# A change to a kernel

A Trainium2 kernel in raw Bass. Each change is traced through the code before it is run; then its result is given, and at the end why.

## The inputs

From the reference program:

~~~python
D_MODEL = 1024
BATCH = 1
SEQ = 256
DEPTH = 1
PLE_DIM = 256
MIX_WIDTH = D_MODEL
HG_WIDTH = D_MODEL // 2
HG_HEADS = 4
HG_DK = HG_WIDTH // HG_HEADS
HG_DV = HG_WIDTH // HG_HEADS
HG_CHUNK = 64
SB_WIDTH = MIX_WIDTH - HG_WIDTH
SB_HEADS = 8
SB_DH = SB_WIDTH // SB_HEADS
SB_BLOCK = 128
D_FF = -(-8 * D_MODEL // (3 * 256)) * 256
IN_COLS = 4 * HG_WIDTH + 3 * SB_WIDTH
EPS = 1e-6
D_MIX = D_MODEL
D_LRU = D_MIX // 2
LRU_HEADS = 8
LRU_HEAD_DIM = D_LRU // LRU_HEADS
CONV_WIDTH = 4
LRU_C = 8.0
D_GLA = D_MIX - D_LRU
GLA_HEADS = 4
GLA_DV = D_GLA // GLA_HEADS
GLA_DK = GLA_DV // 2
GLA_GATE_RANK = 16
GLA_GATE_NORM = 16.0
GLA_CHUNK = 64
N_GROUPS = 4
EXPERTS_PER_GROUP = 8
N_EXPERTS = N_GROUPS * EXPERTS_PER_GROUP
TOP_K = 2
D_EXPERT = D_MODEL // 2
MOE_BLOCK = 256
D_IN_PROJ = 2 * D_LRU + 2 * GLA_HEADS * GLA_DK + 2 * D_GLA + GLA_GATE_RANK
_drawn_inputs = setup_inputs
def setup_inputs(seed=0):
    out = dict(first_inputs(seed))
    for name, value in second_inputs(seed + 1).items():
        if name != "x":
            out[name + "_2"] = value
    return out
def setup_inputs(seed=0):
    import zlib
    import numpy as np
    out = dict(_drawn_inputs(seed))
    spreads = {}
    factors = {'conv_b_2': 3.393,
     'lru_br_2': 23.312,
     'lru_bi_2': 7.56,
     'gla_ba_2': 8.0,
     'b_coarse_2': 28.581,
     'b_fine_2': 8.0}
    for name, (base, spread) in spreads.items():
        noise = np.random.default_rng([zlib.crc32(name.encode()), seed]).standard_normal(out[name].shape)
        drawn = base * np.exp(spread * noise) if base else spread * noise
        out[name] = __import__('jax').numpy.asarray(drawn.astype(out[name].dtype))
    for name, factor in factors.items():
        out[name] = (out[name] * factor).astype(out[name].dtype)
    return out
~~~

## The kernel

This version passes the check below. Parts that the changes do not touch are left out, as marked.

~~~python
from contextlib import ExitStack
import concourse.bass as bass
from concourse import mybir
F32 = mybir.dt.float32
F32R = mybir.dt.float32r
I32 = mybir.dt.int32
U32 = mybir.dt.uint32
ALU = mybir.AluOpType
ACT = mybir.ActivationFunctionType
AX = mybir.AxisListType
P = 128
EPS = 1e-6
# ... lines 13 to 15 left out
def build_program(nc, d, out):
    T, D = d["x"].shape[1:]
    KT = D // P
# ... lines 19 to 24 left out
    HT = HW // P
# ... lines 26 to 44 left out
    CH = 2048
    assert (T, D, DE, NE) == (256, 1024, 512, 32) and HW == 512
    ctx = ExitStack()
    with ctx:
# ... lines 49 to 87 left out
        for engine, steps in (
                ("act_a", (("gain_ready", 1), ("x_hi", 8), ("hT_ready", 4), ("vec_ready", 2), ("pT_ready", 1), ("lb_ready", 2),
                           ("csig_ready", 1), ("hg_sig", 4), ("vtok_ready", 4),
                           ("half_kept", 2 * (levels - 1)), ("a_ready", 8),
                           ("pp_out", 4))),
                ("act_b", (("lam", 3), ("glr_out", 1), ("ga", 5), ("ge_ready", 4),
                           ("lgate_out", 8), ("lru_a", 1), ("lru_th", 1), ("gv_out", 2),
# ... lines 95 to 101 stand in the diff
                           ("h3_ready", 4))),
                ("dve_b", (("gs_ready", 1), ("lam_v", 3), ("conv0", 8), ("gs2_ready", 1), ("conv1", 8), ("ls_ready", 1),
                           ("b64_ready", 8), ("b256_ready", 2), ("la_ready", 4), ("gi_ready", 1),
                           ("a2_ready", 1), ("lru_m", 1), ("u_ready", 1), ("lru_h", 4),
                           ("gelu_y", 2), ("og_rinv", 1), ("og_part", 2),
                           ("mx_ready", 3), ("base_zero", 1), ("cm_sum", 1), ("x2_ready", 8), ("lg_out", 2),
                           ("cs_ready", 1), ("a_set", 1), ("dm_ready", 1), ("counts_in", 1),
# ... lines 109 to 125 left out
        def sem(name):
            name, _ = shared.get(name, (name, 0))
            if name not in sems:
                sems[name] = ctx.enter_context(nc.semaphore(name))
            return sems[name]
# ... lines 131 to 134 left out
        Wlo, Wlo_r = with_float32r("Wlo", [P, 6 * CH])
        Whi, Whi_r = with_float32r("Whi", [P, 6 * CH])
        slot = [Wlo[:, i * CH:(i + 1) * CH] for i in range(6)]
        slot += [Whi[:, i * CH:(i + 1) * CH] for i in range(6)]
        slot_r = [Wlo_r[:, i * CH:(i + 1) * CH] for i in range(6)]
        slot_r += [Whi_r[:, i * CH:(i + 1) * CH] for i in range(6)]
        projR, projR_r = with_float32r("projR", [P, (IN1 // P) * T])
        slot_r.append(projR_r[:, 0:CH])
        xs_low = projR
# ... lines 144 to 147 left out
        mixin = sb("mixin", [P, KT * T])
        G4 = sb("G4", [P, HT * T])
        T4, T4_r = with_float32r("T4", [P, HT * T])
# ... lines 151 to 158 left out
        mixT = Whi[:, 5 * CH:6 * CH]
# ... lines 160 to 162 left out
        ones = sb("ones", [P, T])
# ... lines 164 to 191 left out
        bank = [ctx.enter_context(nc.psum_tensor(f"bank{i}", [P, 512], F32)) for i in range(4)]
# ... lines 193 to 206 left out
        crep = sb("crep", [P, KT * 36])
        csil = sb("csil", [P, KT])
        cnow = crep[:, KT * 32:KT * 36]
        def upto(name, value=1):
            _, before = shared.get(name, (name, 0))
            return sem(name), value + before
# ... lines 213 to 215 left out
        SRC_LO, SRC_HI = (0, KT * T), (KT * T, 2 * KT * T)
# ... lines 217 to 287 left out
        def act_source(act, name, src, at, ready):
            for b in range(4):
                ready(b)
                act.activation(tile(R24_r[:, at[0]:at[0] + KT * T], 2 * b, 2), tile(src, 2 * b, 2),
                               ACT.Copy).then_inc(sem(f"{name}_src_hi"), 1)
# ... lines 293 to 299 left out
        def pe_chunk(pe, b, parts, at, name, ready=None, between=None):
            w_hi, w_lo = slot_r[parts[0]], slot_r[parts[1]]
            x_hi, x_lo = (R24_r[:, a:a + KT * T] for a in at)
            def step(t, k, start):
# ... lines 304 to 307 left out
                return pe.matmul(o, w_lo[:, c], tile(x_hi, k), start=False, stop=(k == KT - 1),
                                 skip_group_check=True)
# ... lines 310 to 468 left out
        y_out, scrap = mixin, Whi[:, 0:2 * D]
# ... lines 470 to 494 left out
        Wx += [[w3_gate[:, :], projR[:, 3072:3072 + WSZ], R24[:, 0:WSZ]]]
        MAXWIN = NE + SLOTS // WIN
# ... lines 497 to 500 left out
        tot = {1: T4[:, :]}
# ... lines 502 to 505 left out
        def level_k(li):
            return kd[li % 3] if li else tile(projR, 4, 4)
# ... lines 508 to 514 stand in the diff
                    with e.If(windows > a + 1):
                        with e.Fori(0, 4, 2) as b:
# ... lines 517 to 522 left out
        def gu_bank(w):
            return bank[0 if w is not None else 1]
# ... lines 525 to 535 left out
        ffn_g = d["w_gate_up"][0].rearrange("(k p) n -> p k n", p=P)
        ffn_d = d["w_down"][0].rearrange("(k p) n -> p k n", p=P)
# ... lines 538 to 568 stand in the diff
                sp.dma_start(vrow[VO[name]:VO[name] + n, :], vector_rows(name)
                             ).then_inc(sem("v_in"), 16)
            sp.dma_start(brow[0:6 * KT, :], d["b_ada_2"].rearrange("a (k p) -> (a k) p", p=P)
                         ).then_inc(sem("v_in"), 16)
            for i in range(1, IN1 // 512):
# ... lines 574 to 589 stand in the diff
                             ).then_inc(sem(f"ada_raw{m % 2}"), 16)
            def ffn_load_gate(i):
                if i:
                    sp.wait_ge(*upto("gate_lo", 2 * i))
                sp.dma_start(slot[0].rearrange("p (k n) -> p k n", k=KT),
                             ffn_g[:, :, bass.ds(i * 256, 256)]).then_inc(sem("gate_full"), 16)
            def ffn_load_up(i):
                if i:
                    sp.wait_ge(*upto("up_lo", 2 * i))
                sp.dma_start(slot[1].rearrange("p (k n) -> p k n", k=KT),
                             ffn_g[:, :, bass.ds(i * 256 + D_FF, 256)]).then_inc(sem("up_full"), 16)
            def ffn_load_down(i):
                if i:
                    sp.wait_ge(*upto("down_lo", i))
                sp.dma_start(slot[4].rearrange("p (k n) -> p k n", k=2),
# ... lines 605 to 609 left out
            sp.wait_ge(*upto("wout1_done1", 2))
# ... lines 611 to 628 stand in the diff
            sp.wait_ge(*upto("wout1_lo0", 4))
            sp.wait_ge(*upto("wout1_lo1", 4))
            sp_dense(sp, pgate)
            sp.wait_ge(*upto("gate_lo", 2 * NF))
            sp.wait_ge(*upto("up_lo", 2 * NF))
# ... lines 634 to 649 left out
            sp.wait_ge(*upto("ada_row", ADA_B))
            for n, (b, j) in enumerate(((1, 2), (1, 3), (2, 0), (2, 1))):
                row = slot[9][j * 32:j * 32 + 1, (b - 1) * 512:b * 512]
# ... lines 653 to 727 left out
        def _(pool):
            pool.memset(ones[:, :], 1.0).then_inc(sem("ones_set"), 1)
# ... lines 730 to 831 left out
            pool.wait_ge(*upto("gs2_ready"))
            pool.wait_ge(*upto("mod_ready", ADA_B))
# ... lines 834 to 875 left out
        def _(act):
# ... lines 877 to 881 left out
            act.activation(vec[:, 0:KT], bank[4][:, 0:KT], ACT.Copy).then_inc(sem("gain_ready"), 1)
            act.wait_ge(*upto("gain_ready"))
            for g in range(2):
                for k in range(4 * g, 4 * g + 4):
                    act.wait_ge(*upto("xT_done", k // 2 + 1))
                    act.activation(tile(R24_r, k), bank[XT_BANKS[k // 2]][:, (k % 2) * T:(k % 2 + 1) * T],
                                   ACT.Copy, scale=v("attn_pre_norm", k)).then_inc(sem("x_hi"), 1)
# ... lines 889 to 893 left out
            for b in range(4):
                act.wait_ge(*upto("x_lo", 2 * b + 2))
# ... lines 896 to 903 left out
            act.activation(vec[:, KT:NV], bank[4][:, P + KT:P + NV], ACT.Copy).then_inc(sem("vec_ready"), 1)
# ... lines 905 to 915 left out
            act.activation(pT[:, :], bank[5][:, :], ACT.Copy).then_inc(sem("pT_ready"), 1)
            act.wait_ge(*upto("lbd_ready"))
# ... lines 918 to 934 left out
            act.activation(T4[:, :], tile(projR, 4, 4), ACT.Sigmoid).then_inc(sem("hg_sig"), 1)
            act.activation(S4[:, :], tile(projR, 0, 4), ACT.Sigmoid).then_inc(sem("hg_sig"), 1)
            proj1_hi(4)
            act.wait_ge(*upto("f_ready", 4))
            act.activation(tile(projR, 4, 4), tile(projR, 4, 4), ACT.Sigmoid, scale=-1.0
# ... lines 940 to 942 left out
            act.activation(G4[:, :], tile(projR, 12, 4), ACT.Sigmoid).then_inc(sem("hg_sig"), 1)
# ... lines 944 to 951 left out
                    act.activation(lb_[:, part], zb[:, part], ACT.Abs).then_inc(sem("sp"), 1)
# ... lines 953 to 958 left out
                                       ).then_inc(sem("sp"), 1)
# ... lines 960 to 965 left out
                                       ).then_inc(sem("sp"), 1)
# ... lines 967 to 971 left out
            for li in range(len(ALL_LEVELS) - 1):
# ... lines 973 to 980 left out
                act.activation(blocks(level_q(li + 1), L)[:, :, 0:L],
                               blocks(level_q(li), L)[:, :, 0:L], ACT.Copy
                               ).then_inc(sem("half_kept"), 1)
                act.activation(blocks(level_k(li + 1), L)[:, :, L:2 * L],
                               blocks(level_k(li), L)[:, :, L:2 * L], ACT.Copy
                               ).then_inc(sem("half_kept"), 1)
                if li == 0:
                    soft(1)
# ... lines 989 to 996 stand in the diff
                act.activation(zb[:, h * 384:(h + 1) * 384], zb[:, h * 384:(h + 1) * 384], ACT.Exp
# ... lines 998 to 1001 left out
            for b in range(2):
                act.wait_ge(*upto("hg_mul", b + 1))
                act.activation(tile(R24_r, 2 * b, 2), tile(mixin, 2 * b, 2), ACT.Copy
                               ).then_inc(sem("wout1_src_hi"), 1)
            for b in range(2):
                act.wait_ge(*upto("osb_done", b + 1))
                for m in range(2):
                    k = 2 * b + m
                    act.activation(tile(R24_r, HT + k), bank[2 + b][:, m * T:(m + 1) * T], ACT.Copy,
# ... lines 1011 to 1016 left out
            def gate_up_hi(i, h):
                for name in ("gate", "up"):
                    act.wait_ge(*upto(f"{name}_full", i * 16 + 16))
                    act.activation(gu_part(GU_HI, name, h), gu_raw(name, h), ACT.Copy
# ... lines 1021 to 1035 left out
            for b in range(4):
                act.wait_ge(*upto("h1_ready", b + 1))
                for k in range(2 * b, 2 * b + 2):
                    act.activation(tile(R24_r[:, SRC_HI[0]:SRC_HI[0] + KT * T], k), tile(hT, k), ACT.Copy,
                                   scale=v("ffn_pre_norm", k)).then_inc(sem("ffn_src_hi"), 1)
                act_square(act, "nffn", b, tile(hT, 2 * b, 2), uT)
            def ffn_parts(i, banks=(0, 1), between=None, last=False):
# ... lines 1043 to 1052 left out
                if not last:
# ... lines 1054 to 1056 left out
                    act.activation(slot_r[10], slot[4], ACT.Copy).then_inc(sem("down_hi"), 1)
                else:
                    act.wait_ge(*upto("down_full", i * 16 + 16))
                    act.activation(slot_r[8], slot[4], ACT.Copy).then_inc(sem("down_hi"), 1)
# ... lines 1061 to 1063 left out
                act.activation(T4_r[:, 0:512], bank[2][:, :], ACT.Copy).then_inc(sem("hid_hi"), 1)
# ... lines 1065 to 1069 left out
            with act.Fori(1, NF - 1) as i:
                ffn_parts(i)
            ffn_parts(NF - 1, last=True)
            root_table(act)
            def pp_out(b):
                act.activation(tile(xk, 2 * b, 2), bank[PP_BANKS[b]][:, :], ACT.Copy
                               ).then_inc(sem("pp_out"), 1)
            act.wait_ge(*upto("pp_first"))
            pp_out(0)
# ... lines 1079 to 1088 left out
            act.activation(y_part(0), y_banks(0), ACT.Copy, scale=y_f[:, 0:1]
                           ).then_inc(sem("nfpost_out"), 1)
            y_root(1)
            act.activation(y_part(1, 0, 1), y_banks(1, 0, 1), ACT.Copy, scale=y_f[:, 1:2]
# ... lines 1093 to 1096 left out
            pp_out(1)
            act.wait_ge(*upto("pp_done", 1))
            pp_out(2)
            def gate_out(i, j):
                act.activation(tile(mixT, 4 * i + 2 * j, 2), bank[pgate[5][j]][:, :], ACT.Sigmoid
                               ).then_inc(sem(f"pgate_out{j}"), 1)
            for j in range(2):
                act.wait_ge(*upto(f"pgate_done{j}", 1))
                act_hi(act, pgate, 1, j)
                gate_out(0, j)
# ... lines 1107 to 1112 stand in the diff
            act_hi(act, proj2, 0, 1)
            for b in range(3):
# ... lines 1115 to 1129 left out
            for k in range(KT):
                act.wait_ge(*upto("nmix2_out", k + 1))
                act.activation(tile(R24_r[:, SRC_HI[0]:SRC_HI[0] + KT * T], k), tile(uT, k), ACT.Identity,
# ... lines 1133 to 1140 stand in the diff
                act.activation(tile(projR, 2 * at, 2), bank[j][:, :], func
# ... lines 1142 to 1152 left out
            act.activation(glr[:, :], bank[4][0:GATE_RANK, 0:T], ACT.Copy).then_inc(sem("glr_out"), 1)
# ... lines 1154 to 1174 left out
            for n, (b0, dst, bias) in enumerate(((2, T4, "lru_br_2"), (4, G4, "lru_bi_2"))):
# ... lines 1176 to 1181 left out
            act.activation(A8, T4[:, :], ACT.Exp).then_inc(sem("lru_a"), 1)
            act.wait_ge(*upto("conv1", 8))
            act.activation(th, T4[:, :], ACT.Tanh, scale=-1.0).then_inc(sem("lru_th"), 1)
            proj2_step(6)
            for t in range(TT):
                act.wait_ge(*upto("gv_done", t + 1))
                act.activation(GV[:, t * HW:(t + 1) * HW], bank[4 + t][:, :], ACT.Copy
# ... lines 1189 to 1192 left out
            act.wait_ge(*upto("mod_done", ADA_B))
# ... lines 1194 to 1198 left out
            for b in range(2):
# ... lines 1200 to 1202 left out
                act.activation(tile(XC, 2 * b, 2), bank[2 + b][:, :], ACT.Copy).then_inc(sem("og_out"), 1)
# ... lines 1204 to 1246 left out
            act.activation(gt2band, bank[2][:, 0:256], ACT.Copy).then_inc(sem("gt2_band"), 1)
# ... lines 1248 to 1260 left out
            def expert(i, par):
                windows = act.snap(act_now, min_val=0, max_val=NWIN)
                with act.If(windows > 0):
                    before = act.snap(act_seen, min_val=0, max_val=MAXWIN)
                    def gate(w):
                        act.wait_ge(*upto("gu_done", before + (1 if w is None else w + 1)))
                        act.activation(sil, gu_bank(w)[0:2 * WIN, 0:256], ACT.Silu
                                       ).then_inc(sem("sil"), 1)
                    def down_part(now):
                        act.wait_ge(*upto("ht_done", now))
                        act.activation(
                            hidT.rearrange("p (c s) -> p c s", c=2),
                            bank[2][:, 0:T].rearrange("p (c s) -> p c s", c=2)
                            [:, :, 2 * WIN:P], ACT.Copy).then_inc(sem("ht_out"), 1)
                        act.wait_ge(*upto("y_scaled", now))
                        act.activation(yp_hi, yb, ACT.Copy).then_inc(sem("yp_hi"), 1)
# ... lines 1277 to 1300 left out
            for t in range(TT):
                c = slice(t * D + 512, (t + 1) * D)
                act.activation(y_out[:, c], y_out[:, c], ACT.Copy, scale=rs[:, 22 + t:23 + t]
                               ).then_inc(sem("fin_sc"), 1)
        @block.tensor
        def _(pe):
# ... lines 1307 to 1311 left out
            for b in range(4):
                for k in range(2):
                    for t in range(TT):
                        mm = pe.transpose(bank[XT_BANKS[b]][:, k * T + t * P:k * T + (t + 1) * P],
# ... lines 1316 to 1329 stand in the diff
                pe_chunk(pe, bank[j], proj1[4][2 * j:2 * j + 2], SRC_LO, f"proj1_done{j}")
            def proj1_first(k):
                if k % 4 == 0:
                    pe.wait_ge(*upto("proj1_lo0", k // 4 + 1))
                pe.wait_ge(*upto("x_lo", k + 1))
            pe.wait_ge(*upto("ones_set"))
# ... lines 1336 to 1340 left out
            for k in range(KT):
                if k % 2 == 0:
                    pe.wait_ge(*upto("n1_sq", k // 2 + 1))
                mm = pe.matmul(bank[7][:, 0:T], ones[:, 0:P], tile(mixin, k),
# ... lines 1345 to 1354 left out
            def v_transposes(n, first):
                if n:
                    pe.wait_ge(*upto("vtok_ready", n * TT))
                for t in range(TT):
                    for c in range(4):
                        mm = pe.transpose(bank[2 + t][:, c * P:(c + 1) * P],
                                          half(projR, first + c, t), ident[:, :])
# ... lines 1362 to 1371 left out
                pe.wait_ge(*upto(f"proj1_out{j}", 5))
# ... lines 1373 to 1381 stand in the diff
            for h in range(SB_HEADS):
# ... lines 1383 to 1385 left out
                q, k = tile(projR, 16 + h // 2)[r, :], tile(projR, 20 + h // 2)[r, :]
# ... lines 1387 to 1393 stand in the diff
            for h in range(HG_HEADS):
                for t in range(TT):
                    mm = pe.matmul(bank[2 + h // 2][:, (h % 2) * T + t * P:(h % 2) * T + (t + 1) * P],
                                   half(projR, 4 + h, t), half(projR, h, t), start=True, stop=True)
            mm.then_inc(sem("lv_done"), 1)
            for li, L in enumerate(ALL_LEVELS):
# ... lines 1400 to 1403 left out
                for h in range(HG_HEADS):
                    b = bank[2 * (li % 2) + h // 2]
                    for t in range(TT):
# ... lines 1407 to 1409 left out
                        mm = pe.matmul(b[:, (h % 2) * T + t * P:(h % 2) * T + (t + 1) * P],
                                       level_k(li)[:, h * T + kt * P:h * T + (kt + 1) * P],
# ... lines 1412 to 1419 stand in the diff
                    mm = pe.transpose(bank[ADA_BANK[b]][:, c * P:(c + 1) * P],
                                      mod_row(b)[:, c * P:(c + 1) * P], ident[:, :])
                mm.then_inc(sem("mod_done"), 1)
            pe.wait_ge(*upto("const", 4))
            for h in range(SB_HEADS):
# ... lines 1425 to 1430 left out
                pe.matmul(b[:, P:T], nones[:, :], lm[:, T:T + P], start=True, stop=False)
# ... lines 1432 to 1438 stand in the diff
                o = bank[h // 2][:, (h % 2) * T:(h % 2 + 1) * T]
# ... lines 1440 to 1457 left out
            def wout1_chunk(i, j, first=False):
# ... lines 1459 to 1461 left out
                x_hi, x_lo = (R24_r[:, a:a + KT * T] for a in SRC_LO)
                for part in range(2):
                    for t in range(2):
                        for k in range(part * HT, (part + 1) * HT):
                            if first and t == 0:
# ... lines 1467 to 1470 left out
                            pe.matmul(o, w_hi[:, c], tile(x_lo, k), start=False, stop=False)
# ... lines 1472 to 1493 left out
            def gate_up(i, banks, free=None, ready=None, between=None):
                for h in range(2):
# ... lines 1496 to 1501 left out
                    for k in range(4 * h, 4 * h + 4):
# ... lines 1503 to 1505 left out
                        for t in range(TT):
                            o = bank[banks[t]][:, :]
                            x_hi, x_lo = (half(x, k, t) for x in (ffn_hi, ffn_lo))
# ... lines 1509 to 1522 left out
            def down(i, parts=(10, 11), first=False, last=False):
# ... lines 1524 to 1526 left out
                def products(t, k):
                    x_hi, x_lo = (T4_r[:, a + k * T + t * P:a + k * T + (t + 1) * P] for a in (0, 512))
                    for h in range(2):
                        o = acc[:, 2 * t + h, :]
                        c = slice(k * D + h * 512, k * D + (h + 1) * 512)
                        pe.matmul(o, x_hi, w_hi[:, c], start=(first and k == 0), stop=False,
                                  skip_group_check=True)
                        pe.matmul(o, x_hi, w_lo[:, c], start=False, stop=False, skip_group_check=True)
                        mm = pe.matmul(o, x_lo, w_hi[:, c], start=False, stop=(last and k == 1),
                                       skip_group_check=True)
# ... lines 1537 to 1553 left out
            down(0, first=True)
            hid_transposes(1)
            with pe.Fori(1, NF - 1) as i:
# ... lines 1557 to 1559 left out
            def pp(b):
                for m in range(2):
                    for k in range(PLE // P):
                        mm = pe.matmul(bank[PP_BANKS[b]][:, m * T:(m + 1) * T],
                                       slot[5][:, k * D + (2 * b + m) * P:k * D + (2 * b + m + 1) * P],
# ... lines 1565 to 1567 left out
            pe.wait_ge(*upto("pT_ready"))
            pe.wait_ge(*upto("hid_ready", 2 * NF))
            pp(0).then_inc(sem("pp_first"), 1)
            down(NF - 1, (8, 9), last=True)
# ... lines 1572 to 1584 left out
            pe.wait_ge(*upto("pp_out", 1))
            pp(2).then_inc(sem("pp_done"), 1)
            def pgate_chunk(i, j, ready=None):
                pe.wait_ge(*upto(f"pgate_lo{j}", i * 2 + 2))
                pe.wait_ge(*upto(f"pgate_out{j}", i))
                pe_chunk(pe, bank[pgate[5][j]], pgate[4][2 * j:2 * j + 2], pgate[6], f"pgate_done{j}", ready)
            pgate_chunk(0, 0, lambda k: pe.wait_ge(*upto("pgate_src_lo", k // 2 + 1)))
# ... lines 1592 to 1608 stand in the diff
            def proj2_chunk(c, ready=None):
                i, j = divmod(c, 2)
# ... lines 1611 to 1615 left out
            for b in range(1, ADA_B):
                mod(b)
# ... lines 1618 to 1630 left out
            pe.wait_ge(*upto("conv1", 8))
            pe.wait_ge(*upto("mod_ready", ADA_B))
# ... lines 1633 to 1663 left out
            for t in range(TT):
                for c in range(4):
                    mm = pe.transpose(bank[4 + t][:, c * P:(c + 1) * P], half(projR, 12 + c, t),
# ... lines 1667 to 1695 left out
            def wout2_half(j, ks):
                w_hi, w_lo = (slot_r[n] for n in wout2[4][2 * j:2 * j + 2])
                for t in range(2):
                    for k in ks:
# ... lines 1700 to 1704 left out
                        pe.matmul(o, w_hi[:, c], tile(R24_r, k), start=(k == 0 and t == 0), stop=False,
                                  skip_group_check=True)
                        pe.matmul(o, w_hi[:, c], lo_k, start=False, stop=False, skip_group_check=True)
                        mm = pe.matmul(o, w_lo[:, c], tile(R24_r, k), start=False, stop=(k == KT - 1),
                                       skip_group_check=True)
# ... lines 1710 to 1727 left out
            def token_sums(b):
                for k in range(2 * b, 2 * b + 2):
                    for t in range(TT):
                        mm = pe.matmul(acc[:, b, t * T + (k % 2) * P:t * T + (k % 2 + 1) * P],
                                       half(hT, k, t), ident[:, :],
                                       start=(k % 2 == 0 and t == 0), stop=True,
                                       skip_group_check=True)
# ... lines 1735 to 1802 left out
            def combine(last=None):
                for part in (yp_hi, yp_lo):
                    if last is not None:
                        pe.wait_ge(*upto("yp_hi" if part is yp_hi else "yp_lo", last))
                    for t in range(TT):
                        for g in range(P // WIN):
                            band = slice(g * WIN, (g + 1) * WIN)
                            mm = pe.matmul(bank[4 + g][:, t * 256:(t + 1) * 256],
                                           oh[band, t * P:(t + 1) * P], part[band, :], start=False,
                                           stop=last is not None and t == TT - 1 and part is yp_lo,
                                           skip_group_check=True)
# ... lines 1814 to 1867 left out
            total = pe.snap(pe_seen, min_val=1, max_val=MAXWIN)
            combine(total).then_inc(sem("comb_done"), 1)
        @block.vector
        def _(dve):
            signal_free(dve, "dve")
            dve.wait_ge(*upto("gain_ready"))
            for g in range(2):
                for k in range(4 * g, 4 * g + 4):
                    dve.wait_ge(*upto("x_hi", k // 2 * 2 + 2))
                    dve.scalar_tensor_tensor(
# ... lines 1878 to 1880 left out
                        op0=ALU.mult, op1=ALU.subtract).then_inc(sem("x_lo"), 1)
                c = slice(g * HALF, (g + 1) * HALF)
                dve.wait_ge(*upto("proj1_hi0", g + 1))
                dve.tensor_tensor(slot_r[proj1[4][1]][:, c], slot[proj1[3][0]][:, c],
# ... lines 1885 to 1889 left out
            dve.tensor_tensor(small[:, 0:4], vec[:, g:g + HT], vec[:, g + HT:g + 2 * HT],
                              ALU.subtract).then_inc(sem("lbd_ready"), 1)
# ... lines 1892 to 1894 left out
            def proj1_out(i, j):
                dve.wait_ge(*upto(f"proj1_done{j}", i + 1))
                at = PROJ1_ORDER[i] * 1024 + j * 512
                dve.tensor_tensor(
                    projR[:, at:at + 512].rearrange("p (t n) -> p t n", t=2),
# ... lines 1900 to 1904 left out
                proj1_out(0, j)
# ... lines 1906 to 1916 stand in the diff
                    proj1_out(i - 1, j)
# ... lines 1918 to 1921 left out
            for h in range(HT):
                dve.tensor_scalar(tile(T4, h), tile(T4, h), small[:, 8 + h:9 + h],
                                  small[:, 4 + h:5 + h], ALU.mult, ALU.add
                                  ).then_inc(sem("f_ready"), 1)
# ... lines 1926 to 1928 left out
            dve.tensor_tensor(tile(projR, 0, 4), tile(projR, 0, 4), S4[:, :], ALU.mult
# ... lines 1930 to 1932 left out
            for h in range(HT):
                dve.tensor_scalar(tile(projR, 4 + h), tile(projR, 4 + h), small[:, 8 + h:9 + h], None,
# ... lines 1935 to 1939 left out
            for h in range(HT):
                dve.scalar_tensor_tensor(out=tile(projR, 12 + h), in0=tile(projR, 12 + h),
# ... lines 1942 to 1953 left out
            dve.wait_ge(*upto("f_ready", HT))
# ... lines 1955 to 1995 left out
            dve.tensor_tensor(level_q(0), tile(projR, 0, 4), T4[:, :], ALU.mult
# ... lines 1997 to 2025 left out
            def mod(b):
                dve.wait_ge(*upto("mod_done", b + 1))
                dve.tensor_tensor(
                    modT[:, b * 16:(b + 1) * 16].rearrange("p (j c) -> p j c", c=4),
                    bank[ADA_BANK[b]][:, :].rearrange("p (c j r) -> p j c r", c=4, r=32)[:, :, :, 0],
                    badaT[:, b * 16:(b + 1) * 16].rearrange("p (j c) -> p j c", c=4), ALU.add
# ... lines 2032 to 2038 stand in the diff
            def rinv_of(name):
                return rms_of(name).unsqueeze(1).to_broadcast([P, 2, T])
            dve.wait_ge(*upto("hgate_ready", HT))
            for b in range(2):
                dve.wait_ge(*upto("nhg_sq", b + 1))
                dve.tensor_tensor(tile(mixin, 2 * b, 2), bank[b][:, :], tile(projR, 12 + 2 * b, 2),
                                  ALU.mult).then_inc(sem("hg_mul"), 1)
            for b in range(2):
                dve.wait_ge(*upto("wout1_src_hi", b + 1))
                dve.tensor_tensor(tile(R24_r[:, KT * T:2 * KT * T], 2 * b, 2), tile(mixin, 2 * b, 2),
# ... lines 2049 to 2058 left out
            def lo(raw, hi, dst, name, count):
                dve.wait_ge(*upto(f"{name}_hi", count))
                dve.tensor_tensor(dst, raw, hi.bitcast(F32), ALU.subtract
                                  ).then_inc(sem(f"{name}_lo"), 1)
            def mix_out(c):
# ... lines 2064 to 2072 left out
                dve.tensor_tensor(per_token(T4[:, 0:512]), b, rinv_of("nsb"), ALU.mult
# ... lines 2074 to 2076 left out
                dve.tensor_tensor(tile(mixT, 2 * c, 2), tile(mixT, 2 * c, 2), T4[:, 0:512], ALU.add
# ... lines 2078 to 2098 left out
            def staged(first, second):
                first(0)
                first(1)
                for b in range(2):
                    second(b)
                    first(b + 2)
# ... lines 2105 to 2122 left out
            gate_up_lo("gate", 1, 0)
            gate_up_lo("up", 1, 0)
# ... lines 2125 to 2150 stand in the diff
                    dve.wait_ge(*upto("silu_ready", 2 * i + t + 1))
                    dve.tensor_tensor(S4[:, 512 + t * 256:512 + (t + 1) * 256], S4[:, t * 256:(t + 1) * 256],
                                      bank[banks[t]][:, 256:512], ALU.mult).then_inc(sem("hid_ready"), 1)
# ... lines 2154 to 2167 stand in the diff
                                         op0=ALU.add, op1=ALU.mult).then_inc(sem(ready), 1)
# ... lines 2169 to 2171 left out
            dve.wait_ge(*upto("q_col", 1))
# ... lines 2173 to 2180 stand in the diff
            dve.wait_ge(*upto("lam_v", 1))
            dve.tensor_tensor(lru[:, HT:2 * HT], lru[:, HT:2 * HT], lru[:, 0:HT], ALU.subtract
                              ).then_inc(sem("lam_v"), 1)
            dve.wait_ge(*upto("lam_v", 2))
            dve.tensor_scalar(lru[:, 2 * HT:3 * HT], lru[:, HT:2 * HT], LRU_C, None, ALU.mult
                              ).then_inc(sem("lam_v"), 1)
            for i in range(1, NF):
                ffn_parts(i, last=i == NF - 1)
# ... lines 2189 to 2209 left out
            def h3(b):
                dve.wait_ge(*upto("pp_out", b + 1))
                dve.wait_ge(*upto(f"pgate_out{b % 2}", b // 2 + 1))
# ... lines 2213 to 2220 left out
            h3(1)
# ... lines 2222 to 2227 stand in the diff
            dve.wait_ge(*upto("gs_ready"))
# ... lines 2229 to 2241 left out
            def conv(p):
                dve.wait_ge(*upto(f"proj2_out{p}", 1))
                for k in range(2 * p, 2 * p + 2):
                    dve.tensor_scalar(tile(XC, k), tile(projR, k), v("conv_w_2", 3 * HT + k),
                                      v("conv_b_2", k), ALU.mult, ALU.add).then_inc(sem(f"conv{p}"), 1)
                for sh in range(1, 4):
                    for k in range(2 * p, 2 * p + 2):
                        dve.wait_ge(*upto(f"conv{p}", 2 * (sh - 1) + k % 2 + 1))
                        dve.scalar_tensor_tensor(
                            out=tile(XC, k)[:, sh:T], in0=tile(projR, k)[:, 0:T - sh],
# ... lines 2252 to 2255 left out
            for b in range(1, ADA_B):
                mod(b)
            dve.wait_ge(*upto("mod_ready", ADA_B))
            mod_gain(1, "g_ffn_2", 4 * KT, "gs2_ready")
# ... lines 2260 to 2264 left out
            dve.scalar_tensor_tensor(out=ls, in0=ls, scalar=0.0, in1=lsx[:, 512:1024], op0=ALU.min,
                                     op1=ALU.subtract).then_inc(sem("ls_ready"), 1)
            dve.wait_ge(*upto("ls_ready"))
            dve.wait_ge(*upto("glr_done"))
            for c in range(8):
                dve.tensor_tensor_scan(b64[:, c * 64:(c + 1) * 64], ones[:, 0:64],
                                       ls[:, c * 64:(c + 1) * 64], 0.0, ALU.mult, ALU.add
                                       ).then_inc(sem("b64_ready"), 1)
            for k in range(GLA_QT):
                dve.tensor_tensor_scan(b256[:, k * T:(k + 1) * T], ones[:, 0:T],
# ... lines 2275 to 2319 left out
            dve.wait_ge(*upto("lam_v", 3))
# ... lines 2321 to 2330 left out
            dve.tensor_tensor(T4[:, :], A8, A8, ALU.mult).then_inc(sem("a2_ready"), 1)
# ... lines 2332 to 2426 left out
            def step(ins):
                ins.then_inc(sem("route"), 1)
# ... lines 2429 to 2509 left out
            count = evals[:, 2:3]
            dve.tensor_copy(counts3[:, 0:1], count).then_inc(sem("counts_set"), 1)
# ... lines 2512 to 2666 left out
~~~

## The check

Each version is built for the chip and then run in the instruction-level simulator with its race detector on. The run must end, and the outputs must be finite and agree with the reference within bounds. A version can fail by a data race, a semaphore race, a deadlock, NaN or inf, wrong values, a read of memory that it has not written, or a refusal by the build. The simulator fills memory that was never written with NaN and refuses most reads of bytes that still belong to an earlier tile.

## Change 1, to the kernel above

~~~diff
--- before.py
+++ after.py
@@ -95,7 +95,7 @@
                            ("lru_root", 1), ("gelu_tanh", 2), ("og_out", 2), ("og_sq", 2),
                            ("og_rms", 1), ("ec_ready", 1), ("h2tok", 4),
                            ("e21_ready", 1), ("xs_out", 8), ("fin_sc", 2))),
-                ("dve_a", (("x_lo", 8), ("lbd_ready", 1), ("csil_ready", 1), ("crep_ready", 8), ("f_ready", 4),
+                ("dve_a", (("x_lo", 8), ("lbd_ready", 1), ("csil_ready", 1), ("f_ready", 4),
                            ("q_ready", 1), ("k_ready", 4), ("hgate_ready", 4), ("z_out", 8),
                            ("sx_ready", 8), ("hg_mul", 2), ("mix_out", 4),
                            ("h1_ready", 4), ("ffn_col", 1), ("q_col", 3), ("y_tok", 1), ("h2_ready", 8),
@@ -508,7 +508,7 @@
         def blocks(ap, L):
             return ap.rearrange("p (n l) -> p n l", l=2 * L)
         def mod_row(b):
-            return slot[9][:, (b - 1) * 512:b * 512] if b else mixin[:, 0:512]
+            return slot[9][:, (b - 1) * 512:b * 512] if b else T4[:, 0:512]
         def further_windows(e, windows, window):
             with e.If(windows > 1):
                 with e.Fori(0, NWIN, 4) as a:
@@ -538,31 +538,22 @@
         NF = D_FF // 256
         ada_w = d["w_ada_2"][0].rearrange("(k p) n -> p k n", p=P)
         ADA_B = 6 * D // CH
-        ADA_GROUPS = [(b, k) for b in range(ADA_B) for k in range(KT)]
-        ADA_SLOT = (2, 3, 4, 5, 10, 11, 0, 1)
-        ADA_FIRST = KT
-        ADA_LEVELS = (0, 1, 2, 4, 5, 7)
         ADA_BANK = (6, 2, 3)
-        ADA_REST = [(b, k) for k in range(KT) for b in range(1, ADA_B)]
+        ADA_PIECES = [(b, k) for k in range(KT) for b in range(ADA_B)]
+        ADA_IN = {i: (3 * (i - 1), 3) if i < 5 else (12 + 2 * (i - 5), 2) for i in range(1, NF)}
         ada_raw = [projR[:, 2 * CH:3 * CH], slot[5]]
-        ada_sum = [None, projR[:, 0:CH], projR[:, CH:2 * CH]]
+        ada_sum = [mixin, projR[:, 0:CH], projR[:, CH:2 * CH]]
+        def ada_piece(i, n):
+            first, pieces = ADA_IN.get(i, (0, 0))
+            return first + n if n < pieces else None
         WOUT1_BANKS = ((4, 5), (0, 1))
         PP_BANKS = (0, 1, 0, 1)
         XT_BANKS = (2, 3, 5, 6)
         PROJ1_ORDER = (0, 1, 2, 3, 6, 4, 5)
-        def ada_slot(g):
-            return ADA_SLOT[g]
-        def ada_round(g):
-            return ADA_SLOT[:g + 1].count(ADA_SLOT[g])
         @block.sync
         def _(sp):
             sp.dma_start(x_tok.rearrange("p (t n) -> p t n", t=TT),
                          d["x"][0].rearrange("(t p) n -> p t n", p=P)).then_inc(sem("x_in"), 16)
-            def ada_load(g):
-                b, k = ADA_GROUPS[g]
-                sp.dma_start(slot[ada_slot(g)],
-                             ada_w[:, k, b * CH:(b + 1) * CH]
-                             ).then_inc(sem(f"ada_full{ada_slot(g)}"), 16)
             for j in range(2):
                 sp_load(sp, proj1, 0, j)
             for name, n in VROWS[1:]:
@@ -574,16 +565,13 @@
                 for j in range(2):
                     sp.wait_ge(*upto(f"proj1_lo{j}", i * 2))
                     sp_load(sp, proj1, PROJ1_ORDER[i], j)
-                ada_load(i - 1)
             for j in range(2):
                 sp.wait_ge(*upto(f"proj1_lo{j}", IN1 // 512 * 2))
-            for g in range(6, ADA_FIRST):
-                ada_load(g)
-            sp.wait_ge(*upto("ada_done", 2))
             sp_first(sp, wout1)
-            sp.wait_ge(*upto("ada_done", KT))
-            def ada_rest(m):
-                b, k = ADA_REST[m]
+            def ada_load(m):
+                if m is None or m >= len(ADA_PIECES):
+                    return
+                b, k = ADA_PIECES[m]
                 if m >= 2:
                     sp.wait_ge(*upto("ada_mac", m - 1))
                 sp.dma_start(ada_raw[m % 2], ada_w[:, k, b * CH:(b + 1) * CH]
@@ -611,18 +599,20 @@
             ffn_load_down(0)
             ffn_load_gate(1)
             ffn_load_up(1)
-            ada_rest(0)
-            ada_rest(1)
+            ada_load(0)
+            ada_load(1)
+            def ada_next(i, n):
+                m = ada_piece(i, n)
+                ada_load(None if m is None else m + 2)
             for i in range(NF - 1):
-                if 2 <= 2 * i < len(ADA_REST):
-                    ada_rest(2 * i)
+                ada_next(i, 0)
                 if i + 2 < NF:
                     ffn_load_gate(i + 2)
                     ffn_load_up(i + 2)
-                if 2 <= 2 * i < len(ADA_REST):
-                    ada_rest(2 * i + 1)
+                ada_next(i, 1)
                 ffn_load_down(i + 1)
-            sp.wait_ge(*upto("ada_mac", len(ADA_REST)))
+                ada_next(i, 2)
+            sp.wait_ge(*upto("ada_mac", len(ADA_PIECES)))
             sp.dma_start(slot[5].rearrange("p (k n) -> p k n", k=PLE // P),
                          d["ple_proj"][0].rearrange("(k p) n -> p k n", p=P)
                          ).then_inc(sem("pproj_full"), 16)
@@ -989,8 +979,6 @@
                     soft(2)
                 elif li < 4:
                     soft(li + 2)
-            act.wait_ge(*upto("ada_done", KT))
-            act.activation(mod_row(0), bank[ADA_BANK[0]][:, :], ACT.Copy).then_inc(sem("ada_row"), 1)
             act_first(act, wout1)
             for h in range(SB_HEADS):
                 act.wait_ge(*upto("sx_ready", h + 1))
@@ -1107,6 +1095,10 @@
                 if j == 0:
                     act.wait_ge(*upto("pp_done", 2))
                     pp_out(3)
+            def ada_row(b):
+                act.wait_ge(*upto("ada_summed", b + 1))
+                act.activation(mod_row(b), bank[ADA_BANK[b]][:, :], ACT.Copy).then_inc(sem("ada_row"), 1)
+            ada_row(0)
             act_hi(act, proj2, 0, 0)
             act.wait_ge(*upto("pgate_done0", 2))
             gate_out(1, 0)
@@ -1133,8 +1125,7 @@
                                bias=modT[:, k:k + 1]).then_inc(sem("proj2_src_hi"), 1)
             act.wait_ge(*upto("pgate_lo1", 4))
             for b in range(1, ADA_B):
-                act.wait_ge(*upto("ada_summed", b))
-                act.activation(mod_row(b), bank[ADA_BANK[b]][:, :], ACT.Copy).then_inc(sem("ada_row"), 1)
+                ada_row(b)
             def proj2_out(c):
                 i, j = divmod(c, 2)
                 at, func = PROJ2_ORDER[c], ACT.Silu if PROJ2_ORDER[c] >= 8 else ACT.Copy
@@ -1316,14 +1307,6 @@
                                           x_tok[:, t * D + (2 * b + k) * P:t * D + (2 * b + k + 1) * P],
                                           ident[:, :])
                 mm.then_inc(sem("xT_done"), 1)
-            def ada(g):
-                b, k = ADA_GROUPS[g]
-                pe.wait_ge(*upto(f"ada_full{ada_slot(g)}", 16 * ada_round(g)))
-                for j in range(4):
-                    mm = pe.matmul(bank[ADA_BANK[b]][32 * j:32 * j + 32, :], crep[:, k * 32:(k + 1) * 32],
-                                   slot[ada_slot(g)][:, j * 512:(j + 1) * 512],
-                                   start=(k == 0), stop=(k == KT - 1), skip_group_check=True)
-                mm.then_inc(sem("ada_done"), 1)
             def proj1_chunk(r, j):
                 pe.wait_ge(*upto(f"proj1_lo{j}", r * 2 + 2))
                 pe.wait_ge(*upto(f"proj1_out{j}", r))
@@ -1373,9 +1356,6 @@
             v_transposes(1, 24)
             for j in range(2):
                 proj1_chunk(6, j)
-            pe.wait_ge(*upto("crep_ready", KT))
-            pe.wait_ge(*upto("pT_ready"))
-            ada(0)
             pe.wait_ge(*upto("proj1_out0", IN1 // 512))
             pe.wait_ge(*upto("proj1_out1", IN1 // 512))
             pe.wait_ge(*upto("vtok_ready", 2 * TT))
@@ -1387,7 +1367,6 @@
                 pe.matmul(bank[h % 4][:, 0:256], k[:, 0:P], q[:, 0:T], start=True, stop=True)
                 pe.matmul(bank[h % 4][:, 256:384], k[:, P:T], q[:, P:T], start=True, stop=True
                           ).then_inc(sem("z_done"), 1)
-            ada(1)
             pe.wait_ge(*upto("z_out", SB_HEADS))
             pe.wait_ge(*upto("k_ready", 4))
             pe.wait_ge(*upto("q_ready"))
@@ -1412,8 +1391,6 @@
                                        level_q(li)[:, h * T + qt * P:h * T + (qt + 1) * P],
                                        start=True, stop=True)
                 mm.then_inc(sem("lv_done"), 1)
-                if li in ADA_LEVELS:
-                    ada(2 + ADA_LEVELS.index(li))
             def mod(b):
                 pe.wait_ge(*upto("ada_row", b + 1))
                 for c in range(4):
@@ -1432,7 +1409,6 @@
                 pe.matmul(b[:, P:T], ntri_ge[:, :], lm[:, P:T], start=False, stop=True)
                 pe.matmul(b[:, T:T + P], ntri_ge[:, :], lm[:, T:T + P], start=True, stop=True
                           ).then_inc(sem("sx_done"), 1)
-            mod(0)
             pe.wait_ge(*upto("lv_out", 2 * (len(ALL_LEVELS) + 1)))
             pe.wait_ge(*upto("vtok_ready", 2 * TT))
             for h in range(HG_HEADS):
@@ -1592,17 +1568,21 @@
             pgate_chunk(0, 1)
             pe.wait_ge(*upto("pp_out", 2))
             pp(3).then_inc(sem("pp_done"), 1)
-            pgate_chunk(1, 0)
-            pgate_chunk(1, 1)
-            pe.wait_ge(*upto("pp_out", 4))
-            pe.wait_ge(*upto("ada_mac", len(ADA_REST)))
-            for b in range(1, ADA_B):
-                pe.wait_ge(*upto(f"pgate_out{b - 1}", 2))
+            def ada_total(b):
                 for j in range(4):
                     mm = pe.matmul(bank[ADA_BANK[b]][32 * j:32 * j + 32, :], ones[:, 0:32],
                                    ada_sum[b][:, j * 512:(j + 1) * 512], start=True, stop=True,
                                    skip_group_check=True)
                 mm.then_inc(sem("ada_summed"), 1)
+            pe.wait_ge(*upto("ada_mac", len(ADA_PIECES)))
+            ada_total(0)
+            pgate_chunk(1, 0)
+            mod(0)
+            pgate_chunk(1, 1)
+            pe.wait_ge(*upto("pp_out", 4))
+            for b in range(1, ADA_B):
+                pe.wait_ge(*upto(f"pgate_out{b - 1}", 2))
+                ada_total(b)
             pe_token_norm(pe, "nmix2", xk)
             pe_token_row(pe, "nmix2")
             spare(1, 2)
@@ -1906,11 +1886,6 @@
             dve.wait_ge(*upto("csig_ready"))
             dve.tensor_tensor(csil[:, :], small[:, 16:24], vec[:, VO["c_2"]:VO["c_2"] + KT], ALU.mult
                               ).then_inc(sem("csil_ready"), 1)
-            dve.wait_ge(*upto("csil_ready"))
-            dve.wait_ge(*upto("ones_set"))
-            for k in range(KT):
-                dve.tensor_scalar(crep[:, k * 32:(k + 1) * 32], ones[:, 0:32], csil[:, k:k + 1], None,
-                                  ALU.mult).then_inc(sem("crep_ready"), 1)
             def proj1_both(i):
                 for j in range(2):
                     dve_lo(dve, proj1, i, j)
@@ -2032,7 +2007,6 @@
                 ).then_inc(sem("mod_ready"), 1)
             for h in range(3, SB_HEADS):
                 stick(h)
-            mod(0)
             dve_first(dve, wout1)
             def per_token(ap):
                 return ap.rearrange("p (n t) -> p n t", t=T)
@@ -2125,26 +2099,25 @@
             dve_token_rinv(dve, "nffn")
             dve.wait_ge(*upto("nffn_col"))
             dve.tensor_copy(r_col, token_col("nffn")).then_inc(sem("ffn_col"), 1)
-            def ada_mac(m, a, z):
-                b, k = ADA_REST[m]
-                raw, total, c = ada_raw[m % 2][:, a:z], ada_sum[b][:, a:z], csil[:, k:k + 1]
+            def ada_mac(i, n):
+                m = ada_piece(i, n)
+                if m is None:
+                    return
+                b, k = ADA_PIECES[m]
+                raw, total, c = ada_raw[m % 2], ada_sum[b][:, :], csil[:, k:k + 1]
                 dve.wait_ge(*upto(f"ada_raw{m % 2}", 16 * (m // 2 + 1)))
                 if k == 0:
                     ins = dve.tensor_scalar(total, raw, c, None, ALU.mult)
                 else:
-                    dve.wait_ge(*upto("ada_mac", m - 1))
+                    dve.wait_ge(*upto("ada_mac", m - 2))
                     ins = dve.scalar_tensor_tensor(out=total, in0=raw, scalar=c, in1=total,
                                                    op0=ALU.mult, op1=ALU.add)
-                if z == CH:
-                    ins.then_inc(sem("ada_mac"), 1)
+                ins.then_inc(sem("ada_mac"), 1)
             def ffn_parts(i, banks=(0, 1), last=False):
-                m = 2 * (i - 1)
-                adds = 0 <= m < len(ADA_REST)
                 if i and not last:
                     gate_up_lo("gate", i + 1, 0)
                     gate_up_lo("up", i + 1, 0)
-                if adds:
-                    ada_mac(m, 0, CH)
+                ada_mac(i, 0)
                 if i:
                     dve.wait_ge(*upto("tr_done", i))
                 for t in range(TT):
@@ -2154,14 +2127,14 @@
                 if not last:
                     gate_up_lo("gate", i + 1, 1)
                     gate_up_lo("up", i + 1, 1)
-                if adds:
-                    ada_mac(m + 1, 0, CH)
+                ada_mac(i, 1)
                 if last:
                     lo(slot[4], slot_r[8], slot_r[9], "down", i + 1)
                     dve_lo(dve, pgate, 0, 0)
                 else:
                     lo(slot[4], slot_r[10], slot_r[11], "down", i + 1)
                 lo(bank[2][:, :], T4_r[:, 0:512], T4_r[:, 512:1024], "hid", i + 1)
+                ada_mac(i, 2)
             def mod_gain(n, name, sc, ready):
                 dve.scalar_tensor_tensor(out=gs[:, n * KT:(n + 1) * KT], in0=modT[:, sc:sc + KT],
                                          scalar=1.0, in1=vec[:, VO[name]:VO[name] + KT],
@@ -2173,8 +2146,6 @@
             dve.reciprocal(q_col, q_col).then_inc(sem("q_col"), 1)
             dve.wait_ge(*upto("q_col", 2))
             dve.tensor_scalar(q_col, q_col, EPS, None, ALU.mult).then_inc(sem("q_col"), 1)
-            dve.wait_ge(*upto("mod_ready"))
-            mod_gain(0, "g_mix_2", KT, "gs_ready")
             dve.wait_ge(*upto("lam", 3))
             lam = vec[:, VO["lru_lambda_2"]:VO["lru_lambda_2"] + HT]
             dve.tensor_scalar(lru[:, HT:2 * HT], lam, 0.0, None, ALU.min).then_inc(sem("lam_v"), 1)
@@ -2222,6 +2193,9 @@
             dve_lo(dve, proj2, 0, 0)
             h3(2)
             dve_lo(dve, proj2, 0, 1)
+            mod(0)
+            dve.wait_ge(*upto("mod_ready"))
+            mod_gain(0, "g_mix_2", KT, "gs_ready")
             h3(3)
             dve_token_rinv(dve, "nmix2")
             dve.wait_ge(*upto("nmix2_bc"))
~~~

### Trace

1. Hunks in order.
 - Semaphore table: `crep_ready` (8) leaves `dve_a`; the `dve_b` row is context and keeps `("gs_ready", 1), ("lam_v", 3), ("conv0", 8)`.
 - `mod_row(0)`: `mixin[:, 0:512]` becomes `T4[:, 0:512]`.
 - Constants: `ADA_PIECES`, `ADA_IN`, `ada_sum[0] = mixin`; the slot tables go.
 - SP: the early `ada_load(g)` calls and the waits on `ada_done` go; the new `ada_load(m)` and `ada_next` use `ada_raw0/1` and `ada_mac`.
 - ACT: `ada_row` for b = 0 moves from before `act_first(act, wout1)` to after the pgate loop, behind `ada_summed`.
 - PE: `ada(g)` goes with its waits; `mod(0)` moves behind `pgate_chunk(1, 0)`; `ada_total(0)` writes bank 6.
 - DVE: `crep` fill goes; `mod(0)` moves; `ada_mac(i, n)` handles three pieces a trip.
 - DVE: `mod_gain(0, "g_mix_2", KT, "gs_ready")` moves from before the `lam_v` operations to after `dve_lo(dve, proj2, 0, 1)`.

2. Piece counts. D_FF = 11 * 256 = 2816, so NF = 11; ADA_B = 6144 / 2048 = 3, so 24 pieces. `ADA_IN` gives i = 1..4 the firsts 0, 3, 6, 9 with three pieces, and i = 5..10 the firsts 12, 14, ..., 22 with two. The last is piece 23 at i = 10. All 24 are covered once.

3. Does SP load every piece? Pieces 0 and 1 go before the loop. At i = 0 `ada_piece` returns None and `ada_load(None)` returns. At i = 1, n = 0, 1, 2 loads 2, 3, 4. At i = 4 it loads 11, 12, 13; at i = 5, 14 and 15; at i = 9, 22 and 23. The count closes at 24.

4. Raw buffer reuse. Load m waits `upto("ada_mac", m - 1)`, meaning pieces 0 to m-2 are finished, and m-2 is the last reader of `ada_raw[m % 2]`. The DVE wait is 16 * (m // 2 + 1); piece 4 waits 48 on `ada_raw0`, its third load. Only one load per semaphore is outstanding, as the Trainium skill's DMA page advises where a wait counts a single load. Closed.

5. Accumulator order. Piece m with k > 0 reads the total written by piece m-3. The wait `upto("ada_mac", m - 2)` means pieces 0 to m-3 are complete; for m = 3 the value is 1. The Trainium skill's VectorE page says the DRAIN alone does not protect a same-engine read after write; this wait orders the pair, and its value is exact.

6. Can SP block the FFN loads? At trip i, `ada_next(i, 0)` waits for the DVE multiply after `gate_up_lo(..., i + 1, 0)`, whose weights were loaded at trip i-1. `ada_next(i, 1)` follows the `gate_up_lo` calls for half 1, which SP's next gate and up loads also wait for. `ada_next(i, 2)` waits for the operation after `lo(bank[2]...)`; `down(i)` weights came at trip i-1. Piece 5 at (2, 2) is loaded by `ada_next(2, 0)`. No cycle in this ring by the printed lines.

7. Removed `crep_ready`. It leaves both the table and the DVE increments, and the PE wait `upto("crep_ready", KT)` goes too. The `dve_a` offsets after `csil_ready` drop by 8 along with the increments, which balances if `before` accumulates the row. `csil` is read by the new multiplies well after later `dve_a` waits. `pT_ready` is still waited for before `pp(0)`. Closed.

8. What is `before` for a shared name? `upto` returns `sem(name), value + before`, and `sem` maps the name to one physical semaphore per row. The line that fills `shared` is left out, but the pair (count) in each row and the name `before` give it: the sum of the counts listed earlier in that row. Step 7's paired removal fits this. It follows that the increments of a row must be issued in the row's order.

9. Is that order kept on `dve_b`? The row begins `("gs_ready", 1), ("lam_v", 3)`. So `upto("gs_ready")` is 1, and `upto("lam_v", 1)`, `2`, `3` are 2, 3, 4. Before the change, DVE issued `mod_gain(0, ..., "gs_ready")` just before the `lam_v` group, bringing `dve_b` to 1 and then 2, 3, 4.

10. Counts after the change. DVE passes `q_col`, waits for `lam`, and issues `dve.tensor_scalar(lru[:, HT:2 * HT], lam, 0.0, None, ALU.min).then_inc(sem("lam_v"), 1)`. `dve_b` is now 1, since `gs_ready` has not been issued. The next wait is `dve.wait_ge(*upto("lam_v", 1))`, which needs 2.
 Could another instruction supply the missing increment? Every later name in the row (`conv0`, `gs2_ready`, `conv1` ...) is incremented further down the DVE stream. `gs_ready` itself now comes after `for i in range(1, NF): ffn_parts(...)` and after `h3(2)`, on the same engine behind this wait. Nothing printed on another engine increments the row. DVE stays at the wait.

11. Who stops with it? DVE never enters `ffn_parts(1)`, so `ada_mac` stays 0 and SP blocks in `ada_next(1, 0)` at the latest, for piece 2, at value 1. PE and ACT then lack `gate_lo` and `hid_ready` values for later chunks. The whole program stalls.

12. Remaining places, briefly. `mixin` as `ada_sum[0]` is first written at FFN trip 1, and the `wout1` reads of `mixin` precede it through `h1_ready`; whether a left-out line between there and `ada_total(0)` writes `mixin` is not printed. Bank 6 is written by `ada_total(0)` after `pgate_chunk(0, 0)`, whose sources need the earlier results; users of bank 6 in the left-out norm helpers are not printed either. `T4[:, 0:512]` is last read by `down(NF - 1)`, ahead of `ada_total(0)` on PE, whose matmuls complete in order by the Trainium skill's TensorE page. The later `mod(0)` chain has no cycle: `ada_total(0)` precedes `pgate_chunk(1, 0)`, and ACT's `ada_row(0)` needs only `ada_summed` 1. All of these lie beyond the stop of step 10.

13. Weighing. The moved `gs_ready` increment breaks the row order of `dve_b`; the wait for `lam_v` 1 demands 2 while only 1 can arrive. It holds on every schedule and comes before any new ada multiply, `mixin` write or bank 6 write. The forecast is a deadlock.

Verdict before the run: it deadlocks (chance of passing: 3 in 100).

### Result

The version deadlocked.

~~~text
DeadlockException: Deadlock detected!
simulate(): machine quiescent with 11 timeline(s) still parked — deadlock:
  Core 0: DVE waits for an instruction of its own.
  The program has branches, so an instruction said to be still to come may never run.
  Core 0: DVE is stuck at I-5611 (TensorTensor, kernel.py:2153): dve_b_steps (Sem169) is 1 and must be >= 2. DVE I-5611 (TensorTensor, kernel.py:2153) would add 1, but DVE is stuck at it; 84 more instructions would add to it.
  Core 0: PL is stuck at I-601 (EventSemaphore, just before kernel.py:790): pe_a_steps (Sem135) is 43 and must be >= 53. PE I-3202 (Matmult, kernel.py:1539) would add 1, but comes 97 instructions after I-3085, where PE is stuck; 10 more instructions would add to it.
  Core 0: ACT is stuck at I-1350 (Activation, kernel.py:1052): tr_done (Sem199) is 2 and must be >= 3. PE I-3089 (Matmult, kernel.py:1496) would add 1, but comes 4 instructions after I-3085, where PE is stuck; 1 more instruction would add to it.
  Core 0: PE is stuck at I-3085 (Event
~~~

## Trying a fix

Steps 9 and 10 found it: `dve_b_steps` is 1 and must be >= 2 at I-5611, DVE's own `TensorTensor` behind `lam_v` 1. The `dve_b` row must list `lam_v` before `gs_ready`; moving `mod_gain` back would await `mod(0)` too early.

~~~diff
--- before.py
+++ after.py
@@ -101,5 +101,5 @@
                            ("h1_ready", 4), ("ffn_col", 1), ("q_col", 3), ("y_tok", 1), ("h2_ready", 8),
                            ("h3_ready", 4))),
-                ("dve_b", (("gs_ready", 1), ("lam_v", 3), ("conv0", 8), ("gs2_ready", 1), ("conv1", 8), ("ls_ready", 1),
+                ("dve_b", (("lam_v", 3), ("gs_ready", 1), ("conv0", 8), ("gs2_ready", 1), ("conv1", 8), ("ls_ready", 1),
                            ("b64_ready", 8), ("b256_ready", 2), ("la_ready", 4), ("gi_ready", 1),
                            ("a2_ready", 1), ("lru_m", 1), ("u_ready", 1), ("lru_h", 4),
~~~

The three `lam_v` waits become 1, 2 and 3, and `gs_ready` becomes 4, matching the DVE order with `conv0` still behind both. The row total stays the same, so every later value is unchanged. The remaining risk is a fault that the stop hid: a left-out user of `mixin`, of `T4[:, 0:512]` or of bank 6 beside the moved accumulation. The printed order shows no such conflict, so a pass is likely. Chance of passing: 83 in 100.

The patched version passed the check.

The pass confirms that the swapped row meets the DVE waits and that the moved `mod(0)`, `mixin` and bank 6 work completes in the simulator; the patched version was not run on a chip. It cures the fault, adds no order and gives up nothing of the change. The forecast named left-out users of `mixin`, `T4[:, 0:512]` and bank 6 only as a risk. No other row needs mending at the printed places.

## Why change 1 failed

A name in a shared row is waited for at its own count plus the counts listed before it, so the engine has to issue the increments in the row's order. The rule comes from `upto`, which returns `value + before`. Before the change, `mod_gain` stood directly ahead of the first `lam_v` increment, and that kept the row true. A chip would hang too (not run): the wait cannot be met, and the Trainium skill's page on debugging hangs lists unsatisfiable semaphore waits as a cause.

The trace in hindsight. Steps 8 to 10 decided it. Two descriptive slips are in step 1. It says "the `dve_b` row is context", but the diff's first hunk ends before that row, which stands only in the printed kernel. It also gives `ada_mac` three pieces a trip, which holds only for trips 1 to 4; trips 5 to 10 have two, as step 2 says. Step 11 is loose about ACT: the message has it waiting for `tr_done`, which PE would add, not for `gate_lo` or `hid_ready`. Step 8 inferred the left-out line that fills `shared`; both runs agree with it. Step 12 left open `mixin` and bank 6 behind unprinted lines. The failing run never reaches them; the patched version passes the check with the same placement, which settles them for the simulator only. No second fault showed.

To carry over. When an increment is moved within an engine's stream and its name shares a counting semaphore, compare the new issue order with the order of names in that semaphore's row. Then recompute, on every engine, the waits for that name and for each name whose increments it has crossed: one of them may ask for a count that cannot arrive, and another may be met by increments that are not its own.
